# A change to a kernel

A Trainium2 kernel in raw Bass. Each change is traced through the code before it is run; then its result is given, and at the end why.

## The inputs

From the reference program:

~~~python
D_MODEL = 1024
BATCH = 1
SEQ = 256
DEPTH = 2
CHUNK = 128
N_SGU_GROUPS = 8
SGU_WIDTH = D_MODEL
SGU_GROUP = SGU_WIDTH // N_SGU_GROUPS
DIFF_HEAD_DIM = 64
N_DIFF_HEADS = D_MODEL // (2 * DIFF_HEAD_DIM)
DIFF_QK_WIDTH = N_DIFF_HEADS * 2 * DIFF_HEAD_DIM
DIFF_V_WIDTH = N_DIFF_HEADS * 2 * DIFF_HEAD_DIM
Q_BLOCK = 128
ROPE_THETA = 10000.0
N_BRANCH = 2
IN_WIDTH = 2 * SGU_WIDTH + 2 * DIFF_QK_WIDTH + DIFF_V_WIDTH + N_BRANCH * D_MODEL
SPLITS = [SGU_WIDTH, 2 * SGU_WIDTH, 2 * SGU_WIDTH + DIFF_QK_WIDTH,
          2 * SGU_WIDTH + 2 * DIFF_QK_WIDTH,
          2 * SGU_WIDTH + 2 * DIFF_QK_WIDTH + DIFF_V_WIDTH]
D_FF = 2816
ALPHA = (2.0 * DEPTH) ** 0.25
BETA = (8.0 * DEPTH) ** -0.25
LN_EPS = 1e-5
DEPTH_2 = 1
GRID_W = 64
CTX_LEN = 256
NA_HEADS = 8
NA_HEAD_DIM = 64
NA_WIN_ROWS = 8
NA_WIN_COLS = 16
GLA_HEADS = 4
GLA_DK = 64
GLA_DV = 128
GLA_GATE_RANK = 16
GLA_GATE_TAU = 16.0
GLA_LOG_ALPHA_MIN = -1.0
GLA_CHUNK = 64
N_MOD = 6
NORM_EPS = 1e-6
def setup_inputs(seed=0):
    out = dict(first_inputs(seed))
    for name, value in second_inputs(seed + 1).items():
        if name != "x":
            out[name + "_2"] = value
    return out
def setup_inputs(seed=0):
    import zlib
    import numpy as np
    out = dict(_drawn_inputs(seed))
    spreads = {}
    factors = {'gate_b': 8.0,
     'sgu_ln_g': 8.0,
     'sgu_ln_b': 8.0,
     'sgu_b': 8.0,
     'lam': 3.629,
     'diff_ln_g': 8.0,
     'b_mod_2': 2.829,
     'norm1_g_2': 5.413,
     'norm2_g_2': 3.695,
     'na_q_norm_g_2': 8.0,
     'na_k_norm_g_2': 8.0,
     'na_rpb_2': 8.0,
     'gla_norm_g_2': 8.0}
    for name, (base, spread) in spreads.items():
        noise = np.random.default_rng([zlib.crc32(name.encode()), seed]).standard_normal(out[name].shape)
        drawn = base * np.exp(spread * noise) if base else spread * noise
        out[name] = __import__('jax').numpy.asarray(drawn.astype(out[name].dtype))
    for name, factor in factors.items():
        out[name] = (out[name] * factor).astype(out[name].dtype)
    return out
~~~

## The kernel

This version passes the check below. Parts that the changes do not touch are left out, as marked.

~~~python
import math
from contextlib import ExitStack
import numpy as np
import concourse.bass as bass
from concourse import mybir
F32 = mybir.dt.float32
F32R = mybir.dt.float32r
ALU = mybir.AluOpType
ACTF = mybir.ActivationFunctionType
AX = mybir.AxisListType
D = 1024
T = 256
# ... lines 13 to 59 left out
    def did(self, *names, by=1):
        self.n += by
        for name in names:
            self.value[name] = self.n
        return self.sem
# ... lines 65 to 70 left out
class Engine:
    def __init__(self, e):
        self.e, self.past, self.counting = e, {}, isinstance(e, Nobody)
    def wait_ge(self, signal, name):
        value = 1 if self.counting else signal.value[name]
        if self.past.get(signal, 0) < value:
            self.e.wait_ge(signal.sem, value)
            self.past[signal] = value
class Ring:
    def __init__(self, n):
        self.n, self.i, self.freed, self.slot, self.before = n, -1, [()] * n, {}, {}
    def use(self, name, *freed_by):
        self.i = (self.i + 1) % self.n
        self.slot[name], self.before[name] = self.i, self.freed[self.i]
        self.freed[self.i] = freed_by
class Weights:
    def __init__(self, chunks, parts, whole, summed, split=None, sum_up=None):
        self.chunks, self.parts, self.whole, self.summed = chunks, parts, list(whole), sorted(summed)
        self.taken = self.back = self.n = 0
        self.loaded, self.done, self.split, self.sum_up = 1, set(), split, sum_up
    def load(self):
        while self.loaded < len(self.chunks) and (self.loaded < 3 or self.loaded - 3 in self.done):
            self.loaded += 1
    def next(self, low):
        n, (c, j) = self.n, self.parts[self.n]
        self.n += 1
        if j == len(self.chunks[c][3]) - 1:
# ... lines 98 to 100 left out
    def ahead(self, upto, low="dve"):
        while self.n < min(upto, len(self.parts)) and self.n - 4 < self.back:
            self.load()
            if self.summed and self.summed[0] < min(self.parts[self.n][0], self.loaded):
# ... lines 105 to 109 left out
            if self.parts[self.n][0] >= self.loaded:
# ... lines 111 to 136 left out
        for _ in range(tail):
            self.give_back()
    def take_whole(self):
        c = self.whole.pop(0)
        self.load()
# ... lines 142 to 148 stand in the diff
                                        for b in range(0, width, bw)]))
    def chunk_b(w, k0, nk, c0, width, at):
        src = w[k0 * 128:(k0 + nk) * 128, c0:c0 + width].rearrange("(k p) c -> p k c", p=128)
        n = 1024 // width
        chunks.append((src, nk, width, [(slice(a, a + n), slice(0, width), n, width, at) for a in range(0, nk, n)]))
    def plan_mod(n, ks=(0, 4)):
        for k in ks:
            chunk_b(I["w_mod_2"][0], k, 4, n * 512, 512, STANDS)
            chunks[-1] = (*chunks[-1][:3], [])
    def plan_ffn(w1, w3, w2, last=False, mods={}):
        for f in range(0, NF, 2):
            chunk_a(w1, 0, 8, f * 128)
            chunk_a(w3, 0, 8, f * 128)
            if f in mods:
                on_dve[len(chunks)] = mods[f]
# ... lines 164 to 169 left out
                for k in (0, 8, 16):
                    chunk_a(w2, k, min(8, NF - k), c * 256)
    for l in range(2):
        plan_ffn(I["ffn_w1"][l, 0], I["ffn_w3"][l, 0], I["ffn_w2"][l, 0], mods=MODS[2 * l])
        plan_mod((1, 7)[l])
# ... lines 175 to 180 stand in the diff
            chunk_a(w, 0, 8, c)
        for k in range(0, 8, 2):
            chunk_b(w, k, 2, 4096, 1024, MOVES)
        for c in range(5120, 7168, 256):
            chunk_a(w, 0, 8, c)
# ... lines 186 to 204 left out
    before_bias = len(chunks) - 3
# ... lines 206 to 211 left out
    for c in range(0, 1024, 512):
        chunk_a(I["w_branch_na_2"][0], 0, 4, c, 512, 256)
    for c in range(0, 1024, 256):
        chunk_a(I["w_out_2"][0], 0, 8, c)
    plan_mod(11)
# ... lines 217 to 223 stand in the diff
    for _off, _kind in ((0, "S"), (1, "E"), (3, "T"), (4, "O"), (5, "N"), (7, "X")):
        ATT.setdefault(2 * _h + _off, []).append((_kind, _h))
ATT = [sorted(ATT.get(_s, []), key=lambda x: x[1]) for _s in range(22)]
NA = {}
for _u in range(16):
    for _off, _kind in ((0, "S"), (2, "T"), (3, "O")):
        NA.setdefault(_u + _off, []).append((-_off, _u, _kind))
# ... lines 231 to 287 left out
def program(nc, I, out):
    ctx = ExitStack()
    def sb(stack, name, shape, dt=F32):
        return stack.enter_context(nc.sbuf_tensor(name, list(shape), dt))
    def shifted(stack, name, n):
        room = sb(stack, name, [128, n * T + 64], F32R)
        return lambda by: room[:, by:by + n * T].rearrange("p (k c) -> p k c", k=n)
    def some(stack, name, n, shape, dt=F32):
        return [sb(stack, f"{name}{i}", shape, dt) for i in range(n)]
# ... lines 297 to 303 stand in the diff
        B2 = second_banks()
        CST, ROWS, TAB, GB, CXIN, C2IN, WAIN, NMIN, STORED = [signal("s_" + n) for n in (
            "cst", "rows", "tables", "gb", "ctx", "c2", "wa", "nm", "stored")]
        XIN = [signal(f"s_x{i}") for i in range(2)]
        FIRST = [signal(f"s_first{i}") for i in range(2)]
        RAW = [signal(f"s_raw{i}") for i in range(3)]
        MIN = [signal(f"s_mixer{i}") for i in range(2)]
        BIAS = [signal(f"s_bias{h}") for h in range(8)]
        ROT = [signal(f"s_rotary{i}") for i in range(4)]
        MM, TURN, SMALL, MOD = [signal("s_pe_" + n) for n in ("gemm", "turn", "small", "mod")]
        WHI, XHI, AFF, AMX, AAT, AMD, A2 = [signal("s_act_" + n) for n in ("w", "x", "ffn", "mix", "att", "mod", "two")]
        WLO, XLO, DFF, DLN, DMX, DAT, DMD, D2 = [signal("s_dve_" + n) for n in ("w", "x", "ffn", "ln", "mix", "att", "mod", "two")]
        WLP, PST, PLN, PMX, PAT, P2 = [signal("s_pool_" + n) for n in ("w", "start", "ln", "mix", "att", "two")]
        signals = [CST, ROWS, TAB, GB, CXIN, C2IN, WAIN, NMIN, STORED, *XIN, *FIRST, *RAW, *MIN, *BIAS, *ROT, MM, TURN, SMALL, MOD,
                   WHI, XHI, AFF, AMX, AAT, AMD, A2, WLO, XLO, DFF, DLN, DMX, DAT, DMD, D2, WLP, PST, PLN, PMX, PAT, P2]
        bank = [ctx.enter_context(nc.psum_tensor(f"bank{i}", [128, 512], F32)) for i in range(8)]
        cst = sb(ctx, "cst", [128, C_SHARED])
        modc = sb(ctx, "modc", [128, 48, 2])
        raw = some(ctx, "raw", 3, [128, 2048])
        whi = some(ctx, "whi", 4, [128, 1024 + 64], F32R)
        wlo = some(ctx, "wlo", 4, [128, 1024 + 64], F32R)
        XTf = sb(ctx, "XTf", [128, 8, T])
        half = sb(ctx, "half", [128, 16])
# ... lines 327 to 352 left out
        cm, cos, sin = csa[:, 0:256], csa[:, 256:512], csa[:, 512:768]
# ... lines 354 to 359 left out
        with ExitStack() as st:
# ... lines 361 to 365 left out
            mtmp = some(st, "mtmp", 6, [128, T])
# ... lines 367 to 432 left out
        def raw_part(n):
            c, j = parts[n]
            _, nk, width, hs = chunks[c]
            ks, cs = hs[j][0:2]
            return raw[c % 3][:, 0:nk * width].rearrange("p (k c) -> p k c", k=nk)[:, ks, cs]
        def hi_part(n):
            a, b, at = chunks[parts[n][0]][3][parts[n][1]][2:]
            return whi[n % 4][:, at:at + a * b].rearrange("p (k c) -> p k c", k=a)
        def lo_part(n):
            a, b, at = chunks[parts[n][0]][3][parts[n][1]][2:]
            return wlo[n % 4][:, at:at + a * b].rearrange("p (k c) -> p k c", k=a)
        def raw_whole(c):
            return raw[c % 3][:, 0:2048].rearrange("p (k c) -> p k c", k=4)
        tm = []
        for l in range(2):
            r = Ring(6)
            for n in range(16):
                r.use(("s", n), (ROT[n % 4], ("turned", l, n)), (DMX, ("cos", l, n)))
                r.use(("u", n), (PMX, ("rot", l, n)))
            for n in range(8):
                r.use(("g", n), (XLO, ("ha", l, n)))
            for n in range(8):
                r.use(("m", n), (XLO, ("m", l, n)))
            tm.append(r)
        evr = Ring(4)
        for j in (1, 0):
            for k in range(8):
                evr.use((j, k), (XLO, ("two", j, k)))
        ntr = Ring(3)
        for n in range(2):
            ntr.use(("qg", n), (P2, ("rotq", n)))
        for t in range(2):
            ntr.use(("q", t), (TURN, ("q", t)))
        for n in range(2):
            ntr.use(("kg", n), (P2, ("rotk", n)))
        for t in (2, 3):
            ntr.use(("k", t), (TURN, ("k", t)))
        for h in range(4):
            ntr.use(("at", h), (P2, ("at", h)))
        t2r = Ring(4)
        for n in range(2):
            t2r.use(("uq", n), (P2, ("rotq", n)))
        for n in range(2):
            t2r.use(("uk", n), (P2, ("rotk", n)))
        for h in range(4):
            t2r.use(("og", h), (XLO, ("og", h)))
        for m in range(8):
            t2r.use(("y", m), (XLO, ("y", m)))
        for k in range(8):
            t2r.use(("sq", k), (SMALL, ("sq", k)))
        for k in range(8):
            t2r.use(("h2", k), (XLO, ("h2", k)))
        for m in range(8):
            t2r.use(("out", m), (TURN, ("out", m // 2)))
        def chunk_here(q, c, j=None):
            if c:
                q.wait_ge(RAW[c % 3], c)
            else:
                q.wait_ge(FIRST[j], j)
# ... lines 492 to 496 left out
        def part_free(q, n):
            if n >= 4:
                q.wait_ge(MM, ("w", n - 4))
        def ring_free(q, ring, name):
            for signal_, done in ring.before[name]:
                q.wait_ge(signal_, done)
        def first_block_gone(q):
            q.wait_ge(MM, ("vg", 3))
# ... lines 505 to 508 left out
        def linear_attention_gone(q):
# ... lines 510 to 512 left out
            q.wait_ge(SMALL, "o")
            q.wait_ge(A2, ("kn", 3))
        def sync(e):
            q = Engine(e)
            def load(c):
# ... lines 518 to 520 left out
                elif c - 3 in on_dve:
                    q.wait_ge(DMD, ("whole", c - 3))
                elif c >= 3:
                    q.wait_ge(MOD, ("whole", c - 3))
                src, nk, width, _ = chunks[c]
                dst = raw[c % 3][:, 0:nk * width].rearrange("p (k c) -> p k c", k=nk)
                e.dma_start(dst, src).then_inc(RAW[c % 3].did(c, by=16), 16)
            def load_first(j):
                src, nk, width, hs = chunks[0]
# ... lines 530 to 535 stand in the diff
                    src = bass.AP(rpb.tensor, rpb.offset + h * 465 + (5 - j) * 31 - 48, [[1, 64], [31, 6], [1, 64]])
                    e.dma_start(BT[64 * j:64 * j + 64, h, :, :], src).then_inc(BIAS[h].did(h, by=16), 16)
            def store(c):
                q.wait_ge(A2, ("out", c))
                e.dma_start(out[0, :, c * 256:(c + 1) * 256].rearrange("(t p) c -> p t c", p=128),
                            OUT[:, :, c * 256:(c + 1) * 256]).then_inc(STORED.did(c, by=16), 16)
            e.dma_start(cst[:, :], I["cst"][:, 0:C_SHARED]).then_inc(CST.did(0, by=16), 16)
            for t in range(2):
                e.dma_start(X[:, t, :], I["x"][0, t * 128:(t + 1) * 128, :]).then_inc(XIN[t].did(t, by=16), 16)
# ... lines 545 to 550 stand in the diff
                load_bias(h)
            for c in range(before_bias + 8, len(chunks) - 4):
                load(c)
            store(0)
            for c in range(len(chunks) - 4, len(chunks) - 1):
                load(c)
            store(1)
            load(len(chunks) - 1)
            store(2)
            store(3)
            q.wait_ge(STORED, 3)
        def tensor(e):
            q, w = Engine(e), Weights(chunks, parts, whole, on_dve)
# ... lines 564 to 567 left out
            def gemm_a(o, X, *names, n=None, nk=8, k0=0, w0=0, nc_=128, first=True, last=True, back=True, ready=None, coming=None):
# ... lines 569 to 571 left out
                if coming:
# ... lines 573 to 583 left out
                    m.then_inc(MM.did(("w", n), *names), 1)
# ... lines 585 to 597 left out
                m.then_inc(MM.did(*names), 1)
            def gemm_b(name, nparts, nk, X, tiles, banks, width, ready=None, tail=4, between=None):
                def product(n, p, ti, t, names):
# ... lines 601 to 615 left out
                    if names:
                        m.then_inc(MM.did(*names), 1)
# ... lines 618 to 643 left out
            def turn_x(s, t):
                for c in range(2):
# ... lines 646 to 650 left out
                    m.then_inc(TURN.did(("x", s, t, c)), 1)
# ... lines 652 to 660 left out
            def modulation(g, i):
# ... lines 662 to 670 left out
                settle(b).then_inc(MOD.did(("columns", g)), 1)
                emptied[b] = ((DMD, g),)
            def modulation_whole(g, h):
# ... lines 674 to 681 left out
                m.then_inc(MOD.did(("whole", c), ("mod", g)), 1)
            def mod_columns(g, b, m):
                q.wait_ge(AMD, ("row", g))
                q.wait_ge(TAB, "cmb")
                for j in range(4):
                    mm = e.matmul(bank[b][:, 2 * j:2 * j + 2], spare[0:m, j * 128:(j + 1) * 128], cmb[0:m, :], start=True, stop=True)
                mm.then_inc(MOD.did(("columns", g)), 1)
# ... lines 689 to 728 left out
            def turn_rows():
                q.wait_ge(ROWS, "rows")
                e.transpose(bank[7][:, 0:128], rows, ident).then_inc(TURN.did("rows"), 1)
                emptied[7] = ((AMD, "cols"),)
            def mixer(l):
                s = 3 * l + 1
                calls = [0]
                def turn_ws():
# ... lines 737 to 740 left out
                    for b in range(2):
# ... lines 742 to 744 left out
                        m.then_inc(TURN.did(("ws", l, b)), 1)
# ... lines 746 to 757 left out
                for g2 in range(4):
                    b = 6 + g2 % 2
                    q.wait_ge(DMX, ("v", l, 1))
                    q.wait_ge(AMX, ("ws", l, 1))
# ... lines 762 to 766 left out
                    m.then_inc(SMALL.did(("sgu", l, g2)), 1)
# ... lines 768 to 785 left out
                def turn_p(h):
# ... lines 787 to 790 left out
                    m.then_inc(TURN.did(("p", l, h)), 1)
                    emptied[6] = ((AAT, ("p", l, h)),)
                def values(h):
                    A_, hs = AT[h % 2], slice(h * 128, (h + 1) * 128)
                    q.wait_ge(AAT, ("p", l, h))
                    q.wait_ge(AMX, ("val", l, 1, 1))
# ... lines 797 to 802 left out
                def turn_o(h):
# ... lines 804 to 807 left out
                    m.then_inc(TURN.did(("o", l, h)), 1)
# ... lines 809 to 853 left out
            def modulated(j, k2, b):
# ... lines 855 to 859 left out
                m.then_inc(TURN.did(("two", j, k2)), 1)
                emptied[b] = ((D2, ("two", j, 2 * k2 + 1)),)
            def second():
# ... lines 863 to 869 left out
                def between():
# ... lines 871 to 878 left out
                    if calls[0] == 3:
                        for k2 in range(4):
# ... lines 881 to 886 left out
                            m.then_inc(TURN.did(("tf", k2)), 1)
# ... lines 888 to 922 left out
                def g1():
                    q.wait_ge(A2, "z")
                    q.wait_ge(WAIN, "wa")
# ... lines 926 to 931 left out
                def g4():
                    q.wait_ge(D2, ("ke", 3))
                    q.wait_ge(P2, ("kw", 3))
                    for src, col0, key in ((EN, 0, "ke"), (LA, T, "kw")):
                        for d2 in range(2):
# ... lines 937 to 942 left out
                            m.then_inc(TURN.did((key, d2)), 1)
                            emptied[b] = ((A2, (key, d2)),)
                def g5():
# ... lines 946 to 955 left out
                    m.then_inc(SMALL.did("s0"), 1)
                    emptied[b] = ((A2, ("s0", 1)),)
                def g6():
                    for n in range(4):
# ... lines 960 to 969 left out
                        m.then_inc(SMALL.did(("u", n)), 1)
                        emptied[b] = ((D2, "states"),)
                def g7():
                    q.wait_ge(D2, ("ki", 3))
                    q.wait_ge(P2, ("qd", 3))
                    for h in range(4):
# ... lines 976 to 983 left out
                        m.then_inc(SMALL.did(("at", h)), 1)
                        emptied[b] = ((D2, ("at", h)),)
                def g8():
# ... lines 987 to 1004 left out
                    m.then_inc(SMALL.did("o"), 1)
                def g10():
                    q.wait_ge(D2, "ogn")
                    for h2 in range(2):
# ... lines 1009 to 1014 left out
                        m.then_inc(TURN.did(("og", h2)), 1)
# ... lines 1016 to 1064 left out
                def na_turn(u):
# ... lines 1066 to 1069 left out
                    m.then_inc(TURN.did(("np", u)), 1)
                    emptied[6] = ((AAT, ("np", u)),)
                def na_values(u):
# ... lines 1073 to 1082 left out
                    m.then_inc(SMALL.did(("no", u)), 1)
# ... lines 1084 to 1145 left out
                def finish(c):
# ... lines 1147 to 1153 left out
                    m.then_inc(TURN.did(("out", c)), 1)
# ... lines 1155 to 1172 left out
            q.wait_ge(DMX, "zero")
            warm(5)
            q.wait_ge(CST, 0)
            for t in range(2):
                q.wait_ge(XIN[t], t)
# ... lines 1178 to 1192 left out
        def scalar(e):
# ... lines 1194 to 1200 left out
            def turn_x(s, t):
                for c in range(2):
                    b = (0, 1, 2, 0)[2 * t + c]
                    q.wait_ge(TURN, ("x", s, t, c))
                    e.activation(XTh[:, 4 * c:4 * c + 4, t * 128:(t + 1) * 128], bank[b][:, :].rearrange("p (k c) -> p k c", k=4),
                                 ACTF.Copy).then_inc(XHI.did(("x", s, t, c)), 1)
            def mod_row(g):
                q.wait_ge(MOD, ("mod", g))
                q.wait_ge(MOD, ("columns", g - 1))
                e.activation(spare[0:2, :], bank[3][0:2, :], ACTF.Copy).then_inc(AMD.did(("row", g)), 1)
            def ffn_up(i, at):
                Hh, _, S, Hf = FFN[i]
                for f in range(0, NF, 2):
# ... lines 1214 to 1216 left out
                    for j in range(2):
# ... lines 1218 to 1220 left out
                        q.wait_ge(MM, ("up", i, k))
# ... lines 1222 to 1228 left out
            def turn_rows():
                q.wait_ge(TURN, "rows")
# ... lines 1231 to 1247 left out
            def mixer(l):
                calls = [0]
                def turn_ws():
                    calls[0] += 1
                    if calls[0] == 5:
                        for b in range(2):
                            q.wait_ge(TURN, ("ws", l, b))
                            e.activation(wsT[:, 4 * b:4 * b + 4, :], bank[b][:, :].rearrange("p (a b) -> p a b", a=4), ACTF.Copy).then_inc(
                                AMX.did(("ws", l, b)), 1)
                w.pass_b(8, 3, turn_ws)
                for t in range(2):
                    if t:
                        w.more(3)
# ... lines 1261 to 1278 stand in the diff
                for n in range(8):
                    w.pass_by(1)
                    q.wait_ge(MM, ("u", l, n))
                    ring_free(q, tm[l], ("g", n))
                    e.activation(mtmp[tm[l].slot["g", n]][:, :], bank[n % 4][:, 0:T], ACTF.Gelu).then_inc(AMX.did(("u", l, n)), 1)
                    if n:
                        high("ha", HAh, n - 1, mtmp[tm[l].slot["g", n - 1]], ("a", l, n - 1))
                high("ha", HAh, 7, mtmp[tm[l].slot["g", 7]], ("a", l, 7))
                w.pass_b(8, 2)
                for t in range(2):
                    if t:
                        w.more(3)
                    q.wait_ge(MM, ("val", l, t))
                    for c in range(2):
                        e.activation(VAL[:, t, c * 512:(c + 1) * 512], bank[4 + 2 * t + c][:, :], ACTF.Copy).then_inc(
                            AMX.did(("val", l, t, c)), 1)
                q.wait_ge(DMX, ("lam", l, 1))
                e.activation(lp[:, 2:4], lp[:, 0:2], ACTF.Exp).then_inc(AMX.did(("lam", l)), 1)
# ... lines 1297 to 1303 left out
                def turn_p(h):
                    q.wait_ge(TURN, ("p", l, h))
                    if h >= 2:
                        q.wait_ge(SMALL, ("o", l, h - 2))
                    e.activation(AT[h % 2][:, :], bank[6][:, 0:384], ACTF.Copy).then_inc(AAT.did(("p", l, h)), 1)
                def squares(h):
                    v = sv[h % 2]
                    q.wait_ge(SMALL, ("o", l, h))
                    if h >= 2:
                        q.wait_ge(TURN, ("o", l, h - 2))
# ... lines 1314 to 1316 left out
                def high_o(h):
                    q.wait_ge(TURN, ("o", l, h))
                    q.wait_ge(DMX, ("dg", l))
# ... lines 1320 to 1330 left out
                for n in range(16):
                    w.pass_by(1)
                    q.wait_ge(MM, ("gate", l, n))
                    q.wait_ge(DMX, ("gbh", l))
                    q.wait_ge(DMX, ("sg", l, 7))
# ... lines 1336 to 1355 left out
            def context():
                calls = [0]
                q.wait_ge(CXIN, 0)
# ... lines 1359 to 1365 left out
            def second():
# ... lines 1367 to 1371 left out
                def between():
# ... lines 1373 to 1376 left out
                    if calls[0] == 3:
                        for k2 in range(4):
                            q.wait_ge(TURN, ("tf", k2))
# ... lines 1380 to 1383 left out
                q.wait_ge(MM, ("vg", 0))
                first_block_gone(q)
                for ti, t in enumerate((2, 3, 0, 1)):
                    q.wait_ge(MM, ("vg", ti))
                    e.activation(VG[:, t, :], bank[ti][:, :], ACTF.Copy).then_inc(A2.did(("vg", ti)), 1)
                for n in range(2):
                    w.pass_by(1)
                    q.wait_ge(MM, ("qg", n))
# ... lines 1392 to 1395 left out
                def squares(name, t, buf):
                    q.wait_ge(MM, (name, t))
# ... lines 1398 to 1402 left out
                q.wait_ge(MM, "z")
                e.activation(ZL, bank[B2["z"]][0:32, :], ACTF.Copy).then_inc(A2.did("z"), 1)
                def headturn(name, t, dst, scale):
# ... lines 1406 to 1408 left out
                    q.wait_ge(TURN, (name, t))
# ... lines 1410 to 1412 left out
                def g1():
                    for db in range(4):
                        q.wait_ge(SMALL, ("gate", db))
# ... lines 1416 to 1432 left out
                def g4():
                    for key, dst in (("ke", KET), ("kw", KWT)):
                        for d2 in range(2):
                            q.wait_ge(TURN, (key, d2))
# ... lines 1437 to 1439 left out
                def g5():
                    q.wait_ge(SMALL, "s0")
# ... lines 1442 to 1445 left out
                def g9():
                    q.wait_ge(SMALL, "o")
# ... lines 1448 to 1452 left out
                for n in range(2):
                    w.pass_by(1)
                    q.wait_ge(MM, ("kg", n))
# ... lines 1456 to 1488 left out
                for t in range(4):
                    q.wait_ge(MM, ("v", t))
                    e.activation(V2[:, t, :], bank[B2["v", t]][:, :], ACTF.Copy).then_inc(A2.did(("v", t)), 1)
                for n in range(4):
                    w.pass_by(1)
                    q.wait_ge(MM, ("so", n))
# ... lines 1495 to 1501 left out
                q.wait_ge(MM, ("v", 3))
# ... lines 1503 to 1509 left out
                def na_turn(u):
                    q.wait_ge(TURN, ("np", u))
                    if u >= 2:
                        q.wait_ge(SMALL, ("no", u - 2))
# ... lines 1514 to 1530 left out
                for n in range(16):
                    w.pass_by(1)
                    q.wait_ge(MM, ("gate2", n))
# ... lines 1534 to 1560 left out
                q.wait_ge(MM, ("wo", 7))
# ... lines 1562 to 1567 left out
                for c in range(4):
                    for k0 in (0, 8, 16):
                        for j in range(2):
                            w.pass_by(1)
                        if k0 == 0 and c:
                            q.wait_ge(TURN, ("out", c - 1))
                            e.activation(OUT[:, :, (c - 1) * 256:c * 256], bank[c - 1][:, :].rearrange("p (t c) -> p t c", t=2),
                                         ACTF.Copy).then_inc(A2.did(("out", c - 1)), 1)
                q.wait_ge(TURN, ("out", 3))
# ... lines 1577 to 1597 left out
        def vector(e):
# ... lines 1599 to 1605 left out
            def sum_up(c):
# ... lines 1607 to 1609 left out
                if h == 0 and g:
                    q.wait_ge(MOD, ("columns", BEFORE[g]))
# ... lines 1612 to 1629 left out
            def mod_columns(g, b):
                q.wait_ge(MOD, ("columns", g))
# ... lines 1632 to 1657 left out
            def layernorm(j, g, gbn, turn=True):
                for t in range(2):
                    q.wait_ge(MM, ("down", j // 3 * 2 + j % 3 // 2, t) if j % 3 != 1 else ("out", j // 3, t))
# ... lines 1661 to 1670 left out
                    q.wait_ge(GB, gbn)
# ... lines 1672 to 1683 left out
            def mixer(l):
                w.pass_b(8, 3)
                w.more(3)
                for t in range(2):
                    for c in range(2):
                        q.wait_ge(AMX, ("V", l, t, c))
                        e.bn_stats(st6[:, t, c, :], V[:, t, c * 512:(c + 1) * 512]).then_inc(DMX.did(("stats", l, t, c)), 1)
                    q.wait_ge(DMX, ("stats", l, t, 1))
                    e.bn_aggr(mv[:, t, :], st6[:, t, :, :].rearrange("p a b -> p (a b)")).then_inc(DMX.did(("aggr", l, t)), 1)
                    q.wait_ge(DMX, ("aggr", l, t))
                    e.tensor_scalar(rs[:, t, 0:1], mv[:, t, 1:2], LN_EPS, None, ALU.add).then_inc(DMX.did(("var", l, t)), 1)
                    q.wait_ge(GB, (1, 5)[l])
                    e.scalar_tensor_tensor(V[:, t, :], V[:, t, :], mv[:, t, 0:1], gb[:, 0, :], ALU.subtract, ALU.mult).then_inc(
                        DMX.did(("vg", l, t)), 1)
                    q.wait_ge(PMX, ("rs", l, t))
                    q.wait_ge(DMX, ("vg", l, t))
                    e.scalar_tensor_tensor(V[:, t, :], V[:, t, :], rs[:, t, 1:2], gb[:, 1, :], ALU.mult, ALU.add).then_inc(DMX.did(("v", l, t)), 1)
                def times_cos(n):
                    dst, j, scale = (Q, K)[n // 8], n % 8, (0.125, 1.0)[n // 8]
                    q.wait_ge(AMX, ("qk", l, n))
                    e.scalar_tensor_tensor(dst[:, j, :], mtmp[tm[l].slot["s", n]][:, :], scale, cos, ALU.mult, ALU.mult).then_inc(
                        DMX.did(("cos", l, n)), 1)
                def times_sin(n):
                    u, scale = mtmp[tm[l].slot["u", n]], (0.125, 1.0)[n // 8]
                    q.wait_ge(ROT[n % 4], ("turned", l, n))
                    e.scalar_tensor_tensor(u[:, :], u[:, :], scale, sin, ALU.mult, ALU.mult).then_inc(DMX.did(("sin", l, n)), 1)
                for n in range(16):
                    w.pass_by(1)
                    if n:
                        times_cos(n - 1)
                    if n > 1:
                        times_sin(n - 2)
                times_cos(15)
                q.wait_ge(MIN[l], "in")
                for g in range(8):
                    o = bank[6 + g // 2 % 2][:, (g % 2) * 256:(g % 2) * 256 + 256].rearrange("p (t c) -> p t c", t=2)
                    q.wait_ge(SMALL, ("sgu", l, g // 2))
                    e.tensor_tensor(SG[:, g, :].rearrange("p (t c) -> p t c", t=2), o,
                                    bs[:, g, :].unsqueeze(1).broadcast_to([128, 2, 128]), ALU.add).then_inc(DMX.did(("sg", l, g)), 1)
# ... lines 1723 to 1725 left out
                for n in range(8):
# ... lines 1727 to 1729 left out
                    if n:
                        low("ha", HAl, HAh, n - 1, mtmp[tm[l].slot["g", n - 1]])
                low("ha", HAl, HAh, 7, mtmp[tm[l].slot["g", 7]])
                w.pass_b(8, 2)
                w.more(3)
                for j in range(2):
                    e.tensor_tensor_reduce(
                        lamt[:, 128 * j:128 * j + 64], lamt[:, 128 * j:128 * j + 64], lamt[:, 128 * j + 64:128 * j + 128],
                        1.0, 0.0, ALU.mult, ALU.add, lp[:, j:j + 1]).then_inc(DMX.did(("lam", l, j)), 1)
                q.wait_ge(AMX, ("lam", l))
                e.scalar_tensor_tensor(lamv[:, 0:1], lp[:, 3:4], -LAM_INIT[l], lp[:, 2:3], ALU.add, ALU.subtract).then_inc(DMX.did(("neglam", l)), 1)
                e.tensor_scalar(lamv[:, 1:2], col(R_DG + l), 1.0 - LAM_INIT[l], None, ALU.mult).then_inc(DMX.did(("dg", l)), 1)
                e.tensor_scalar(gbh[:, :], cols[:, R_GB + 16 * l:R_GB + 16 * l + 16], 0.5, None, ALU.mult).then_inc(DMX.did(("gbh", l)), 1)
                def maxima(h):
                    P_, v = P[h % 2], sv[h % 2]
                    if h >= 2:
                        q.wait_ge(TURN, ("p", l, h - 2))
                    for m in range(2):
                        b = 4 + m
                        q.wait_ge(SMALL, ("s", l, h, m))
# ... lines 1750 to 1755 left out
                def weigh(h):
# ... lines 1757 to 1760 left out
                    q.wait_ge(DMX, ("neglam", l))
# ... lines 1762 to 1793 left out
                for n in range(8):
                    w.pass_by(1)
                    q.wait_ge(MM, ("b0", l, n))
                    q.wait_ge(PMX, ("gate", l, n))
                    e.tensor_tensor(SG[:, n, :], bank[(16 + n) % 3][:, 0:T], G[:, n, :], ALU.mult).then_inc(DMX.did(("b0", l, n)), 1)
                    if 16 + n < len(ATT):
                        attention(16 + n)
                for n in range(8):
                    w.pass_by(1)
                    q.wait_ge(MM, ("b1", l, n))
                    q.wait_ge(PMX, ("gate", l, 8 + n))
                    ring_free(q, tm[l], ("m", n))
                    e.tensor_tensor(mtmp[tm[l].slot["m", n]][:, :], bank[(24 + n) % 3][:, 0:T], G[:, 8 + n, :], ALU.mult).then_inc(
# ... lines 1807 to 1811 left out
            def unit_rows(j, src, t, at):
# ... lines 1813 to 1815 left out
                if j == 0:
                    q.wait_ge(TURN, ("two", 1, 3))
# ... lines 1818 to 1824 left out
            def modulated(j, k2, b):
                q.wait_ge(TURN, ("two", j, k2))
# ... lines 1827 to 1851 left out
            def second():
# ... lines 1853 to 1872 left out
                def rope(name, n, dst, src, u, b, scale):
                    q.wait_ge(SMALL, (name, n))
# ... lines 1875 to 1907 left out
                def g2():
                    q.wait_ge(C2IN, "c2")
# ... lines 1910 to 1929 left out
                def g6():
                    q.wait_ge(A2, ("s0", 1))
                    for step in range(3):
                        for d in range(2):
# ... lines 1934 to 1936 left out
                            q.wait_ge(SMALL, ("u", n))
# ... lines 1938 to 1944 left out
                def g7():
                    gm = cc(C_GM, 256)
                    for h in range(4):
                        s = NT[ntr.slot["at", h]]
                        q.wait_ge(SMALL, ("at", h))
# ... lines 1950 to 1995 left out
                for h in range(4):
                    s = tmp[t2r.slot["og", h]]
                    q.wait_ge(TURN, ("og", h // 2))
# ... lines 1999 to 2002 left out
                def na_maxima(u):
                    h, t = u // 2, u % 2
                    b, P_, v = 4 + u % 2, NP[u % 3], nv[u % 3]
                    q.wait_ge(SMALL, ("ns", u))
                    q.wait_ge(P2, ("bias", h))
                    if u >= 3:
                        q.wait_ge(TURN, ("np", u - 3))
# ... lines 2010 to 2034 left out
                for m in range(8):
# ... lines 2036 to 2039 left out
                    q.wait_ge(MM, ("gla", m))
# ... lines 2041 to 2044 left out
                for m in range(8):
# ... lines 2046 to 2049 left out
                    q.wait_ge(MM, ("na", m))
# ... lines 2051 to 2056 left out
                for n in range(8):
                    w.pass_by(1)
                    q.wait_ge(MM, ("wo", n))
                    e.scalar_tensor_tensor(XTf[:, n, :], bank[(32 + n) % 3][:, 0:T], sh[:, 16 + n, 0:1], XTf[:, n, :], ALU.mult,
                                           ALU.add).then_inc(D2.did(("wo", n)), 1)
                q.wait_ge(SMALL, ("sq", 7))
# ... lines 2063 to 2086 left out
                for c in range(4):
                    for k0 in (0, 8, 16):
                        for j in range(2):
                            w.pass_by(1)
                            if k0 == 16:
                                m = 2 * c + j
                                q.wait_ge(MM, ("down2", m))
# ... lines 2094 to 2096 left out
            e.memset(XTf[:, 0:2, :], 0.0).then_inc(DMX.did("zero"), 1)
# ... lines 2098 to 2110 left out
        def gpsimd(e):
# ... lines 2112 to 2117 left out
            w = Weights(chunks, parts, whole, on_dve, split)
            def load_gb(n, g, b):
                e.dma_start(gb[:, 0, :], bass.AP(g.tensor, g.offset, [[0, 128], [1, D]])).then_inc(GB.did(by=16), 16)
                e.dma_start(gb[:, 1, :], bass.AP(b.tensor, b.offset, [[0, 128], [1, D]])).then_inc(GB.did(n, by=16), 16)
            def load_rows():
                def row(at, n, src):
                    e.dma_start(rows[at:at + n, :], src.rearrange("(n c) -> n c", c=128)).then_inc(ROWS.did(by=16), 16)
                e.memset(rows, 0.0).then_inc(PST.did("rows"), 1)
                q.wait_ge(PST, "rows")
                e.dma_start(rows[0:32, :], I["gate_b"].rearrange("l b (n c) -> (l b n) c", c=128)).then_inc(ROWS.did(by=16), 16)
                e.dma_start(rows[R_DG:R_DG + 2, :], I["diff_ln_g"]).then_inc(ROWS.did(by=16), 16)
# ... lines 2129 to 2133 left out
                e.dma_start(rows[R_BA:R_BA + 4, :], I["gla_b_alpha_2"][0].rearrange("d (n c) -> (d n) c", c=128)).then_inc(ROWS.did(by=16), 16)
                e.dma_start(rows[R_GN:R_GN + 1, :], I["gla_norm_g_2"]).then_inc(ROWS.did(by=16), 16)
                for j in range(2):
                    e.dma_start(rows[R_NQ:R_NQ + 1, j * 64:j * 64 + 64], I["na_q_norm_g_2"]).then_inc(ROWS.did(by=16), 16)
                    e.dma_start(rows[R_NK:R_NK + 1, j * 64:j * 64 + 64], I["na_k_norm_g_2"]).then_inc(ROWS.did("rows", by=16), 16)
# ... lines 2139 to 2148 left out
            def mixer(l):
                q.wait_ge(DLN, ("y", 3 * l, 1, 1))
                e.dma_start(ws, I["sgu_w"][l].rearrange("g t r -> t g r")).then_inc(MIN[l].did(by=16), 16)
                bsrc, lsrc = I["sgu_b"][l], I["lam"][l]
                e.dma_start(bs, bass.AP(bsrc.tensor, bsrc.offset, [[0, 128], [128, 8], [1, 128]])).then_inc(MIN[l].did(by=16), 16)
                e.dma_start(lamt, bass.AP(lsrc.tensor, lsrc.offset, [[0, 128], [1, 256]])).then_inc(MIN[l].did("in", by=16), 16)
                q.wait_ge(MIN[l], "in")
# ... lines 2156 to 2159 left out
                for t in range(2):
                    q.wait_ge(DMX, ("var", l, t))
                    e.tensor_tensor(rs[:, t, 1:2], rs[:, t, 0:1], nhalf, ALU.pow).then_inc(PMX.did(("rs", l, t)), 1)
                q.wait_ge(DMX, ("v", l, 1))
                load_gb((2, 6)[l], I["ln_g"][l, 1], I["ln_b"][l, 1])
                def rotate(n):
                    dst, j = (Q, K)[n // 8], n % 8
# ... lines 2167 to 2174 stand in the diff
                    w.pass_by(1)
                    s = mtmp[tm[l].slot["g", n]]
                    q.wait_ge(AMX, ("u", l, n))
                    q.wait_ge(DMX, ("sg", l, n))
                    e.tensor_tensor(s[:, :], s[:, :], SG[:, n, :], ALU.mult).then_inc(PMX.did(("a", l, n)), 1)
                    if n < 2:
# ... lines 2181 to 2189 left out
                for n in range(16):
                    w.pass_by(1)
                    q.wait_ge(AMX, ("gate", l, n))
# ... lines 2193 to 2198 left out
                for n in range(8):
                    w.pass_by(1)
                    s = mtmp[tm[l].slot["m", n]]
                    q.wait_ge(DMX, ("b1", l, n))
# ... lines 2203 to 2207 left out
            def second():
# ... lines 2209 to 2213 left out
                e.dma_start(c2[:, :], I["cst"][:, C_FIRST:C_IN]).then_inc(C2IN.did("c2", by=16), 16)
# ... lines 2215 to 2217 left out
                for d in range(2):
                    e.dma_start(SO[16 * d:16 * d + 16, 2 + d, :], I["gla_w_alpha_2"][0, d]).then_inc(WAIN.did("wa", by=16), 16)
                e.dma_start(nm[:, :, :], I["cst"][:, C_IN:C_CMB].rearrange("p (a c) -> p a c", a=2)[:, :, 0:64]).then_inc(NMIN.did("nm", by=16), 16)
# ... lines 2221 to 2250 left out
                def bias(h):
                    q.wait_ge(NMIN, "nm")
                    q.wait_ge(BIAS[h], h)
# ... lines 2254 to 2295 left out
            e.dma_start(csa[:, :], I["cst"][:, C_SHARED:C_FIRST]).then_inc(TAB.did(by=16), 16)
            e.dma_start(cmb[:, :], I["cst"][0:4, C_CMB:C_CMB + 2]).then_inc(TAB.did("cmb", by=16), 16)
# ... lines 2298 to 2302 left out
            for l in range(2):
# ... lines 2304 to 2312 left out
                if l:
                    e.dma_start(CX[:, :, :], I["ctx_2"][0].rearrange("(t p) c -> p t c", p=128)).then_inc(CXIN.did(0, by=16), 16)
# ... lines 2315 to 2355 left out
~~~

## The check

Each version is built for the chip and then run in the instruction-level simulator with its race detector on. The run must end, and the outputs must be finite and agree with the reference within bounds. A version can fail by a data race, a semaphore race, a deadlock, NaN or inf, wrong values, a read of memory that it has not written, or a refusal by the build. The simulator fills memory that was never written with NaN and refuses most reads of bytes that still belong to an earlier tile. The race detector takes semaphore waits and drains, with what follows from them, as order. Queue order serves between TensorE's matmuls and transposes, except in the row-tile case below; on another engine it does not order a compute instruction's write after an earlier compute instruction's read, whatever the distance. It also counts as data races, when nothing orders them, two engines on one PSUM bank and 32-partition quadrant, reads included; two matmuls from different row tiles of one tiling mode into one bank and quadrant; and two Pool instructions in which different Q7 cores both read or both write the same 16 partitions, the cores being counted from each operand's start partition. A wait on an engine's compute instruction covers its earlier compute instructions. Most reads of SBUF or PSUM bytes last written under another tensor's name are refused, padding included.

## Change 1, to the kernel above

~~~diff
--- before.py
+++ after.py
@@ -142,7 +142,7 @@
         self.done.add(c)
         return c
 def plan(I):
-    chunks, on_dve = [], {}
+    chunks, on_dve, first_qk = [], {}, []
     def chunk_a(w, k0, nk, c0, width=256, bw=128):
         src = w[k0 * 128:(k0 + nk) * 128, c0:c0 + width].rearrange("(k p) c -> p k c", p=128)
         chunks.append((src, nk, width, [(slice(0, nk), slice(b, min(b + bw, width)), nk, min(bw, width - b), STANDS)
@@ -175,6 +175,7 @@
         w = I["w_in"][l]
         for k in range(0, 8, 2):
             chunk_b(w, k, 2, 1024, 1024, MOVES)
+        first_qk.append(len(chunks))
         for c in range(2048, 4096, 256):
             chunk_a(w, 0, 8, c)
         for c in range(0, 1024, 256):
@@ -217,7 +218,7 @@
     plan_ffn(I["w_ffn_gate_2"][0], I["w_ffn_up_2"][0], I["w_ffn_down_2"][0], last=True)
     whole = [c for c in range(len(chunks)) if not chunks[c][3] and c not in on_dve]
     parts = [(c, j) for c in range(len(chunks)) for j in range(len(chunks[c][3]))]
-    return chunks, parts, whole, on_dve, before_bias
+    return chunks, parts, whole, on_dve, before_bias, first_qk
 MOVES, STANDS = 48, 0
 ATT = {}
 for _h in range(8):
@@ -297,7 +298,7 @@
     def signal(name):
         return Signal(ctx.enter_context(nc.semaphore(name)))
     with ctx:
-        chunks, parts, whole, on_dve, before_bias = plan(I)
+        chunks, parts, whole, on_dve, before_bias, first_qk = plan(I)
         of_chunk = {}
         for n, (c, j) in enumerate(parts):
             of_chunk.setdefault(c, []).append(n)
@@ -530,6 +531,12 @@
                 dst = raw[0][:, 0:nk * width].rearrange("p (k c) -> p k c", k=nk)
                 cs = hs[j][1]
                 e.dma_start(dst[:, :, cs], src[:, :, cs]).then_inc(FIRST[j].did(j, by=16), 16)
+            def turned(l, n):
+                ring_free(q, tm[l], ("u", n))
+                q.wait_ge(AMX, ("qk", l, n))
+                for p in (0, 32):
+                    e.dma_start(mtmp[tm[l].slot["u", n]][p:p + 32, :], mtmp[tm[l].slot["s", n]][p ^ 32:(p ^ 32) + 32, :]).then_inc(
+                        ROT[n % 4].did(("turned", l, n), by=16), 16)
             def load_bias(h):
                 rpb = I["na_rpb_2"]
                 for j in range(2):
@@ -545,6 +552,10 @@
                 load_first(t)
             for c in range(1, before_bias):
                 load(c)
+                for l in range(2):
+                    if first_qk[l] <= c - 4 < first_qk[l] + 8:
+                        for j in range(2):
+                            turned(l, 2 * (c - 4 - first_qk[l]) + j)
             first_block_gone(q)
             for h in range(8):
                 load(before_bias + h)
@@ -1261,18 +1272,11 @@
                     q.wait_ge(MM, ("V", l, t))
                     for c in range(2):
                         e.activation(V[:, t, c * 512:(c + 1) * 512], bank[4 + 2 * t + c][:, :], ACTF.Gelu).then_inc(AMX.did(("V", l, t, c)), 1)
-                def turned(n):
-                    ring_free(q, tm[l], ("u", n))
-                    q.wait_ge(AMX, ("qk", l, n))
-                    for p in range(0, 128, 32):
-                        e.dma_start(mtmp[tm[l].slot["u", n]][p:p + 32, :], mtmp[tm[l].slot["s", n]][p ^ 32:(p ^ 32) + 32, :]).then_inc(
-                            ROT[n % 4].did(("turned", l, n), by=16), 16)
                 for n in range(16):
                     w.pass_by(1)
                     q.wait_ge(MM, ("qk", l, n))
                     ring_free(q, tm[l], ("s", n))
                     e.activation(mtmp[tm[l].slot["s", n]][:, :], bank[n % 4][:, 0:T], ACTF.Copy).then_inc(AMX.did(("qk", l, n)), 1)
-                    turned(n)
                 def high(name, dst, n, src, made):
                     q.wait_ge(PMX, made)
                     e.activation(dst[:, n, :], src[:, :], ACTF.Copy).then_inc(XHI.did((name, l, n)), 1)
@@ -2167,8 +2171,15 @@
                     q.wait_ge(DMX, ("sin", l, n))
                     q.wait_ge(DMX, ("cos", l, n))
                     e.tensor_tensor(dst[:, j, :], dst[:, j, :], mtmp[tm[l].slot["u", n]][:, :], ALU.add).then_inc(PMX.did(("rot", l, n)), 1)
+                def turned(n):
+                    ring_free(q, tm[l], ("u", n))
+                    q.wait_ge(AMX, ("qk", l, n))
+                    for p in (64, 96):
+                        e.dma_start(mtmp[tm[l].slot["u", n]][p:p + 32, :], mtmp[tm[l].slot["s", n]][p ^ 32:(p ^ 32) + 32, :]).then_inc(
+                            ROT[n % 4].did(("turned", l, n), by=16), 16)
                 for n in range(16):
                     w.pass_by(1)
+                    turned(n)
                     if n > 1:
                         rotate(n - 2)
                 for n in range(8):
~~~

### Trace

1. Hunks in order.
 - `plan`: adds the list `first_qk`, returned as a sixth value.
 - Layer loop of `plan`: appends `len(chunks)` just before the eight q/k chunks.
 - `program`: unpacks six values.
 - `sync`: new `turned(l, n)`, with DMAs for p = 0, 32 from the `s` slot of `mtmp` to the `u` slot, incrementing `ROT[n % 4]` by 16 each.
 - `sync` load loop: after `load(c)`, two `turned` calls for chunk c - 4.
 - `scalar` mixer: `turned` and its call are removed (four DMAs, p = 0, 32, 64, 96).
 - `gpsimd` mixer: new `turned(n)` with p = 64, 96 on the same `ROT[n % 4]`, called before `rotate(n - 2)`.

2. Coverage of the bytes. Sync writes u[0:32] from s[32:64] and u[32:64] from s[0:32]. Pool writes u[64:96] from s[96:128] and u[96:128] from s[64:96]. Together these are the removed four copies, all inside [128, 256] F32 tiles. They are plain copies with no cast, so both the SP queue and the Pool queue may issue them. Coverage is complete.

3. Chunk arithmetic. `chunk_a(w, 0, 8, c)` with width 256 and bw 128 makes two parts, and `range(2048, 4096, 256)` makes 8 chunks, hence 16 parts. `turned(l, 2 * (c - 4 - first_qk[l]) + j)` gives n = 0, 1 at c = first_qk + 4, n = 8, 9 at first_qk + 8, and n = 14, 15 at first_qk + 11. At least 4 + 4 + 8 more w_in chunks follow the q/k chunks before the second part, so c reaches first_qk + 11 in both layers if `before_bias` lies after the mixers. Its line `before_bias = len(chunks) - 3` follows the mixer plan. All 16 copies are issued once per layer.

4. Can the SP queue block the loads that its own waits need? `load(c)` for ordinary chunks waits on use of chunk c - 3, so by then the q/k product of chunk c - 4 should be near. `turned` for n waits on `AMX ("qk", l, n)` and on the previous user of the `u` slot. With Ring(6), s0, u0, s1, u1, s2, u2 take slots 0 to 5, s3 takes 0 and u3 takes 1. So u3 waits on `PMX ("rot", l, 0)`. That rotation is issued at Pool trip 2, after `times_sin(0)` at vector trip 2. Chunks up to first_qk + 5 are already queued when u3 is copied, and trip 2 uses chunk first_qk + 1. The lookahead in `ahead` is bounded by `self.n - 4 < self.back`, about two chunks. No cycle appears here; the inside of `pass_by` is left out.

5. The waits in the removed scalar block were `ring_free(... ("u", n))` and `AMX ("qk", l, n)`. Both are repeated in each new `turned`, so each DMA is ordered after its source write and after the slot's previous reader. The scalar loop keeps `ring_free(q, tm[l], ("s", n))`, which is the consumer side.

6. What do consumers of ROT now wait for? The counter is `self.n += by` and `self.value[name] = self.n`, one running count per signal, in the order in which engine programs are traced. Before the change all 64 increments of one n came from one engine, so ("turned", 0, 0) was 64, ("turned", 0, 4) was 128, and so on. Now two engine functions call `did` with the same name on the same signal.

7. Numbers for ROT[0]. n = 0, 4, 8, 12 in each of two layers gives 8 turns. Tracing `sync` sets ("turned", 0, 0) = 32, ("turned", 0, 4) = 64, up to 256. Tracing `gpsimd` goes on from 256: ("turned", 0, 0) is overwritten by 288, ("turned", 0, 4) by 320, up to 512. Neither set is the 64, 128, ... that a pairwise count needs.

8. Which set does a consumer hold? `Engine.counting` with `Nobody` shows a first, counting pass, and the list `signals` suggests a reset between passes. The driver lines are left out. `did` overwrites the value on every call, so a working real pass must start from n = 0, or later engines would wait for doubled counts. The definitions stand in the order sync, tensor, scalar, vector, gpsimd. If the real pass follows it, `sync` has put back 32 before `scalar` and `vector` read the name, and `gpsimd` has not yet put 288.

9. Consumers under that order. Scalar's s3 does `ring_free` on `(ROT[0], ("turned", 0, 0))`, which is a wait for 32. Vector's `times_sin(0)` does `q.wait_ge(ROT[n % 4], ("turned", l, n))`, also 32. Four increments of 16 can arrive: two from SP and two from Pool, with nothing ordering the two queues. Any two full completions, or a mix of partial ones, reach 32. The DMA page of the Trainium skill says that DMAs in flight sharing one semaphore fill each other's counts, and that one semaphore per in-flight slot is needed. So a wait can be met by different increments.

10. The consequence behind that wait: `times_sin(0)` rewrites all 128 partitions of u0 while Pool's or SP's half may still be landing, and s3 may overwrite slot 0 while a half is still being read. That is also a data race, but it stands behind the ambiguous wait. SP's copies are also late (issued after load c = first_qk + 4), so Pool's two may well supply the 32.

11. The other order. If scalar and vector hold 288, s3 needs 256 increments beyond Pool's first 32, which include SP copies of later turns. Those wait on `AMX ("qk", 0, 4)`, which comes after s3 on the scalar queue, so it would stop for ever. The printed definition order speaks for 32; the left-out driver decides.

12. The remaining places. `first_qk` is filled before use, and both six-value sites agree. Pool's `turned(n)` precedes `rotate(n - 2)`; u_n's slot was last used by rot n - 3, issued one trip earlier on Pool, so that wait does not block itself.

13. Weighing. Sharing `ROT[n % 4]` between two queues under a single running count is broken under either trace order. With the printed order the first thing met is a wait for 32 that SP's or Pool's increments can satisfy: a semaphore race, with the data race on `mtmp` following it. A hang is the second possibility, if gpsimd's values are the ones held. The forecast is a failure by semaphore race.

Verdict before the run: it fails with a semaphore race (chance of passing: 3 in 100).

### Result

The version read memory that it had not written, or went out of bounds.

~~~text
RuntimeError: Attempt to read data for sbuf tensor mtmp1 (id: 57) accessed memory that's potentially conflicting with
  - sums10 (line 292, 
~~~

## Trying a fix

Steps 9 and 10 found this: `times_sin(0)` waits for 32 of the 64 increments on `ROT[0]`, so it reads u0, `mtmp1`, while two copies are missing and partitions still hold `sums10`. The message is cut after "line 292,". Each queue needs its own count.

~~~diff
--- before.py
+++ after.py
@@ -312,9 +312,10 @@
         BIAS = [signal(f"s_bias{h}") for h in range(8)]
         ROT = [signal(f"s_rotary{i}") for i in range(4)]
+        ROTP = [signal(f"s_rotary_pool{i}") for i in range(4)]
         MM, TURN, SMALL, MOD = [signal("s_pe_" + n) for n in ("gemm", "turn", "small", "mod")]
         WHI, XHI, AFF, AMX, AAT, AMD, A2 = [signal("s_act_" + n) for n in ("w", "x", "ffn", "mix", "att", "mod", "two")]
         WLO, XLO, DFF, DLN, DMX, DAT, DMD, D2 = [signal("s_dve_" + n) for n in ("w", "x", "ffn", "ln", "mix", "att", "mod", "two")]
         WLP, PST, PLN, PMX, PAT, P2 = [signal("s_pool_" + n) for n in ("w", "start", "ln", "mix", "att", "two")]
-        signals = [CST, ROWS, TAB, GB, CXIN, C2IN, WAIN, NMIN, STORED, *XIN, *FIRST, *RAW, *MIN, *BIAS, *ROT, MM, TURN, SMALL, MOD,
+        signals = [CST, ROWS, TAB, GB, CXIN, C2IN, WAIN, NMIN, STORED, *XIN, *FIRST, *RAW, *MIN, *BIAS, *ROT, *ROTP, MM, TURN, SMALL, MOD,
                    WHI, XHI, AFF, AMX, AAT, AMD, A2, WLO, XLO, DFF, DLN, DMX, DAT, DMD, D2, WLP, PST, PLN, PMX, PAT, P2]
         bank = [ctx.enter_context(nc.psum_tensor(f"bank{i}", [128, 512], F32)) for i in range(8)]
@@ -449,5 +450,5 @@
             r = Ring(6)
             for n in range(16):
-                r.use(("s", n), (ROT[n % 4], ("turned", l, n)), (DMX, ("cos", l, n)))
+                r.use(("s", n), (ROT[n % 4], ("turned", l, n)), (ROTP[n % 4], ("turned", l, n)), (DMX, ("cos", l, n)))
                 r.use(("u", n), (PMX, ("rot", l, n)))
             for n in range(8):
@@ -1711,4 +1712,5 @@
                     u, scale = mtmp[tm[l].slot["u", n]], (0.125, 1.0)[n // 8]
                     q.wait_ge(ROT[n % 4], ("turned", l, n))
+                    q.wait_ge(ROTP[n % 4], ("turned", l, n))
                     e.scalar_tensor_tensor(u[:, :], u[:, :], scale, sin, ALU.mult, ALU.mult).then_inc(DMX.did(("sin", l, n)), 1)
                 for n in range(16):
@@ -2177,5 +2179,5 @@
                     for p in (64, 96):
                         e.dma_start(mtmp[tm[l].slot["u", n]][p:p + 32, :], mtmp[tm[l].slot["s", n]][p ^ 32:(p ^ 32) + 32, :]).then_inc(
-                            ROT[n % 4].did(("turned", l, n), by=16), 16)
+                            ROTP[n % 4].did(("turned", l, n), by=16), 16)
                 for n in range(16):
                     w.pass_by(1)
~~~

Each signal now has one issuer, and both the sine product and the reuse of the s slot wait for both counts. The copies for n + 4 wait for `("rot", l, n + 1)`, hence come after the wait for n. Four semaphores are added, within the 256 on the core, of which some are reserved. The chief risk is a deadlock: SP's loads now stand behind rotations, and the lookahead inside `pass_by` is left out. The printed bounds make that unlikely. Chance of passing: 85 in 100.

The patched version passed the check.

The run confirms that separate counts, with both waited for, let this version pass; the patched version was not run on a chip. The patch cures the fault and keeps the split over the two queues, at the price of four semaphores. The 32 in the first cause rests on the order in which the left-out driver traces the functions. No run tested the wait in `times_sin` and the release of the "s" slot apart. The cut message prints neither the reading instruction nor the one that last wrote the bytes; it says that the bytes read in `mtmp1` potentially conflict with `sums10`.

## Why change 1 failed

The deciding rule comes from the code's running count and from the DMA page of the Trainium skill: DMAs in flight that share a semaphore fill each other's count, so a wait on that semaphore proves that a set of those copies landed only if it counts all of their increments and no other copy can supply any of them.

Before the change one queue issued all four copies of an n, and one function recorded their count. The name therefore stood for the full 64, and every consumer waited for all 128 partitions.

A chip could be harmed too: where Pool's copies land first, u would be multiplied from stale bytes (not run).

The trace in hindsight. Step 13 ranked the outcome wrongly: "the first thing met is a wait for 32 that SP's or Pool's increments can satisfy: a semaphore race". It assumed that the ambiguous wait is reported before anything behind it.

Step 10 treated the half not landed as an overlap, and never asked what those bytes held. `some(st, "mtmp", 6, [128, T])` stands in an inner `ExitStack`, u0 is the slot's first use in `Ring(6)`, and the check says that most reads of bytes last written under another tensor's name are refused. Step 10 itself noted that Pool's two may well supply the 32; the delay of four chunks on SP makes it likely that SP's half was not yet written.

Step 11's hang did not occur. In the patched version `ROT` and `ROTP` each count one queue, so the order in which the functions are traced no longer matters to the counts.

To carry over. When the DMAs that fill one buffer are split over two queues, make every consumer wait for all the copies of both queues. A semaphore for each queue, both waited for, does so. If a shared count can pass early, ask what the half not yet filled last held.
